# A change to a kernel

A Trainium2 kernel in raw Bass. Each change is traced through the code before it is run; then its result is given, and at the end why.

## The inputs

From the reference program:

~~~python
D_MODEL = 1024
BATCH = 1
SEQ = 512
DEPTH = 1
HEAD_DIM = 64
A_HEADS = D_MODEL // 128
B_HEADS = D_MODEL // 256
C_HEADS = D_MODEL // 256
A_DIM = A_HEADS * HEAD_DIM
B_DIM = B_HEADS * HEAD_DIM
C_DIM = C_HEADS * HEAD_DIM
D_MIX = A_DIM + B_DIM + C_DIM
IN_SPLITS = (A_DIM, A_DIM, A_DIM, A_HEADS, 2 * B_DIM, B_DIM, B_HEADS, B_HEADS, B_DIM, C_DIM, C_DIM, C_DIM, C_DIM)
IN_WIDTH = 3 * A_DIM + A_HEADS + 4 * B_DIM + 2 * B_HEADS + 4 * C_DIM
Q_BLOCK = 128
MLSTM_CHUNK = 64
HGRN_CHUNK = 16
MLSTM_CONV = 4
FFN_CONV = 3
D_FF = ((8 * D_MODEL // 3 + 255) // 256) * 256
EPS = 1e-6
ROPE_THETA = 10000.0
NORM_EPS = 1e-6
DIFF_HEADS = 4
DIFF_HEAD_DIM = 64
DIFF_V_DIM = 2 * DIFF_HEAD_DIM
DIFF_WIDTH = DIFF_HEADS * DIFF_V_DIM
DIFF_QK_COLS = DIFF_HEADS * 2 * DIFF_HEAD_DIM
MLA_HEADS = 4
MLA_NOPE = 128
MLA_ROPE = 64
MLA_V = 128
MLA_Q_RANK = 384
MLA_KV_RANK = 256
MLA_WIDTH = MLA_HEADS * MLA_V
IN_COLS = sum(SPLIT_SIZES)
_drawn_inputs = setup_inputs
def setup_inputs(seed=0):
    out = dict(first_inputs(seed))
    for name, value in second_inputs(seed + 1).items():
        if name != "x":
            out[name + "_2"] = value
    return out
def setup_inputs(seed=0):
    import zlib
    import numpy as np
    out = dict(_drawn_inputs(seed))
    spreads = {}
    factors = {'a_q_g': 5.184,
     'a_k_g': 5.099,
     'out_g': 4.174,
     'norm_ffn_g': 4.647,
     'ffn_conv_b': 4.396,
     'norm_in_2': 3.403,
     'diff_lambda_q1_2': 43.584,
     'diff_lambda_q2_2': 8.0,
     'diff_lambda_k2_2': 8.0,
     'diff_subln_2': 22.538,
     'mla_q_norm_2': 8.0,
     'mla_kv_norm_2': 8.0,
     'diff_lambda_k1_2': 8.0}
    for name, (base, spread) in spreads.items():
        noise = np.random.default_rng([zlib.crc32(name.encode()), seed]).standard_normal(out[name].shape)
        drawn = base * np.exp(spread * noise) if base else spread * noise
        out[name] = __import__('jax').numpy.asarray(drawn.astype(out[name].dtype))
    for name, factor in factors.items():
        out[name] = (out[name] * factor).astype(out[name].dtype)
    return out
~~~

## The kernel

This version passes the check below. Parts that the changes do not touch are left out, as marked.

~~~python
from contextlib import ExitStack
import numpy as np
import concourse.bass as bass
from concourse import mybir
F32 = mybir.dt.float32
F32R = mybir.dt.float32r
BF16 = mybir.dt.bfloat16
I32 = mybir.dt.int32
ACT = mybir.ActivationFunctionType
ALU = mybir.AluOpType
AX = mybir.AxisListType
P = 128
T = 512
NB = T // P
D = 1024
KD = D // P
HD = 64
AH, BH, CH = 8, 4, 4
# ... lines 19 to 48 left out
NCC = sum(n for _, n in CCOL.values())
# ... lines 50 to 53 left out
        at, n = CCOL[name]
# ... lines 55 to 71 left out
def two_blocks(nc, xt_d, w_in_d, b_in_d, w_gate_d, w_out_d, w_up_d, w_down_d, pos_d, w_in2_d, lam_d, w_uq_d, w_ukv_d,
               w_pd_d, w_pm_d, w_out2_d, g_fin_d, par_d, con_d, out_d):
    ctx = ExitStack()
    with ctx:
        base = 1152
        def sb(name, shape, dt, kib):
            return nc.alloc_sbuf_tensor_at(name, shape, dt, offset=base + int(round(kib * KIB)))
# ... lines 79 to 84 left out
        act_step, dve_step = (sem(n) for n in ("act_step", "dve_step"))
# ... lines 86 to 90 left out
        gate_ln, gate_m, gate_rows, gate_cols, negC_ready = (
            sem(n) for n in ("gate_ln", "gate_m", "gate_rows", "gate_cols", "negC_ready"))
        hg_a, hg_a_used, hg_q, hg_att_s, hg_kdT_mm, hg_kdT_s = (
            sem(n) for n in ("hg_a", "hg_a_used", "hg_q", "hg_att_s", "hg_kdT_mm", "hg_kdT_s"))
        hg_kd, hg_cross_mm, hg_sc, hg_u_mm, hg_u_s, hg_scan, hg_rep_mm, hg_dm, hg_in_mm, hg_o_mm, hg_n, hg_done = (
            sem(n) for n in ("hg_kd", "hg_cross_mm", "hg_sc", "hg_u_mm", "hg_u_s", "hg_scan", "hg_rep_mm", "hg_dm", "hg_in_mm", "hg_o_mm", "hg_n", "hg_done"))
        nrm_sq, nrm_mm, nrm_rs, nrm_done, qk_done = (sem(n) for n in ("nrm_sq", "nrm_mm", "nrm_rs", "nrm_done", "qk_done"))
        conv_b, qkB_ready, ml_m_mm, ml_w, ml_e, ml_s_mm, ml_p, ml_o_mm, ml_o_s = (
            sem(n) for n in ("conv_b", "qkB_ready", "ml_m_mm", "ml_w", "ml_e", "ml_s_mm", "ml_p", "ml_o_mm", "ml_o_s"))
# ... lines 100 to 112 left out
        lat_sq, lat_rs, lat_t, lat_hi, lat_lo = (sem(n) for n in ("lat_sq", "lat_rs", "lat_t", "lat_hi", "lat_lo"))
# ... lines 114 to 127 left out
        con = sb("con", [P, NCC], F32, 96)
        par = sb("par", [P, NPC], F32, 100.25)
        small = sb("small", [P, 296], F32, 101.25)
        selb = sb("selb", [P, 8], BF16, 102.4375)
        identb = sb("identb", [P, P], BF16, 102.5)
        maskb = sb("maskb", [P, P], BF16, 102.75)
        M = 104
# ... lines 135 to 148 left out
        qkB = sb("qkB", [P, 4, T], F32, M + 60.25)
# ... lines 150 to 156 left out
        bias_t = sb("bias_t", [P, 1024], F32, M + 96.75)
        gz = sb("gz", [96, T], F32, M + 100.75)
        g1 = sb("g1", [96, T], F32, M + 102.75)
        g2 = sb("g2", [96, T], F32, M + 104.75)
# ... lines 161 to 167 stand in the diff
        Dm = [sb(f"Dm{i}", [P, NB, P], F32, M + (80.75, 82.75, 86.75, 6)[i]) for i in range(4)]
        attS = sb("attS", [P, T], F32, M + 84.75)
        PM = [sb(f"PM{i}", [P, 1280], F32, M + 5 * i) for i in range(2)]
        Oh = sb("Oh", [P, NB, HD + 1], F32, M + 12)
        onB = sb("onB", [P, NB, BH, HD], F32, M + 14)
        sqB = sb("sqB", [P, NB, BH, HD], F32, M + 18)
        Pf = [sb(f"Pf{i}", [P, T], F32, M + (52, 54, 66, 68)[i]) for i in range(4)]
        PTs = [sb(f"PTs{i}", [P, T], F32, M + 56 + 2 * i) for i in range(2)]
        on = sb("on", [P, AH, HD], F32, M + 60)
# ... lines 177 to 209 left out
        qn = sb("qn", [P, 4, T], F32, M + 26)
        kn = sb("kn", [P, 4, T], F32, M + 34)
        mv = sb("mv", [P, NB, T], F32, M + 42)
        qr = sb("qr", [P, 2, T], F32, M + 108)
# ... lines 214 to 230 left out
        bank = [ctx.enter_context(nc.psum_tensor(f"bank{i}", [P, T], F32)) for i in range(6)]
# ... lines 232 to 247 left out
        colB = sm(32)
# ... lines 249 to 275 left out
        tiles = []
        tile_at = {}
        last_use = {}
        def tile(name, of=None):
# ... lines 280 to 293 left out
        order = []
        def stage(*s):
            order.append(s)
# ... lines 297 to 309 left out
        for kind, at in (("a_q", OFF_AQ), ("a_k", OFF_AK), ("a_v", OFF_AV)):
            for i in range(2):
                in_chunk(f"{kind}{i}", at + 256 * i)
        def in_tile(kind, i, of):
            if (kind, i) in tile_at:
                last_use[chunk_of[of]] = tile_at[kind, i]
            else:
                tile((kind, i), of)
            stage(kind, i)
        begun = {}
        def begin(kind, i, until):
            if (kind, i) not in begun:
                tile((kind, i))
            stage("begin", kind, i, begun.get((kind, i), 0), until)
            begun[kind, i] = until
# ... lines 325 to 328 left out
        def first_half(kind, i, of):
            begin(kind, i, 1 if kind in ("c_i", "b_v", "a_v") else KD // 2)
        def two_halves(kind, i, of, between=(), after=()):
# ... lines 332 to 380 left out
        for kind, i, of in (("c_i", 0, "c_i"), ("c_i", 1, "c_i"), ("b_qk", 0, "b_qk0"), ("b_qk", 1, "b_qk0"),
# ... lines 382 to 386 left out
            in_tile(kind, i, of)
# ... lines 388 to 391 left out
                stage("conv", 0)
            if (kind, i) == ("c_g", 0):
                stage("conv", 1)
        each("hg_keys", 1, 2)
# ... lines 396 to 408 stand in the diff
        in_tile("b_o", 1, "b_o")
        stage("conv", 3)
        first_half("b_v", 0, "b_v")
        each("hg_u", 0, 1)
        stage("conv_act")
        stage("hg_in", 0)
        each("hg_scan", 0, 1)
        in_tile("b_v", 0, "b_v")
        first_half("b_v", 1, "b_v")
        stage("hg_o", 0)
# ... lines 419 to 464 stand in the diff
            chunk(f"wo_a{half}", k_out[:, 0:4, 512 * half:512 * half + 512])
        fox = [(qb, h) for qb in range(NB) for h in range(AH)]
        def attention(name, heads, norm, fill_at):
            n = NB * heads
            for u in range(n + 8):
# ... lines 470 to 482 left out
                for late, kind in enumerate(steps, 4 if name == "fox" else 3):
                    qb = (u - late) // heads
                    if (u - late) % heads == heads - 1 and 0 <= qb < NB:
                        if kind == norm:
                            tile((norm, qb))
                        stage(kind, qb)
                for f in fill_at.get(u, []):
                    if f[0] in no_tile:
                        stage(*f)
                    elif len(f) == 3 and isinstance(f[2], int):
                        begin(*f)
                    elif len(f) == 3:
                        in_tile(*f)
# ... lines 496 to 507 stand in the diff
            14: [("wo_b", 2, 4)], 15: wo_b(2),
            16: [("wo_b", 3, 2)], 18: [("wo_b", 3, 4)], 19: wo_b(3), 20: [("wo_b", 4, 2)], 22: [("wo_b", 4, 4)], 23: wo_b(4),
            24: [("wo_b", 5, 2), ("w_later", WO_A)], 25: [("lo", 2)], 27: [("lo", 2)], 28: [("wo_b", 5, 4)], 30: wo_b(5), 32: [("w_later", WO_A + 1)], 33: [("lo", 2)], 34: [("wo_b", 6, 2), ("lo", 2)], 35: [("wo_b", 6, 4)],
            36: wo_b(6) + [("wo_b", 7, 2), ("wo_b", 7, 4)], 37: wo_b(7), 39: [("hold_lo", False)]})
        begin("wo_a", 0, 1)
        begin("wo_a", 1, 1)
        for j in range(KD):
            if j < 2:
                begin("wo_a", j, 2)
# ... lines 517 to 556 left out
        for kind, at in (("dq", OFF_DQ), ("dk", OFF_DK)):
# ... lines 558 to 562 left out
        for kind, at in (("dv", OFF_DV), ("dg", OFF_DG)):
# ... lines 564 to 605 left out
        def rest_of(kind, i):
            of = {"kr": "cq1", "qn": "uqn", "qr": "uqr", "kn": "ukv", "mv": "ukv"}.get(kind, f"{kind}{i // 2}")
            return (kind, i, LAT_OF[i] if kind == "lat" else of)
        def steps_of(*names):
            for name in names:
                for k in range(1, KD):
                    yield (*name, k)
                yield rest_of(*name)
        gates = steps_of(*(("dg", i) for i in range(4)), ("gd", 0), ("gd", 1))
        fill = {}
        for u, n in enumerate((6, 4, 4, 4, 4, 4, 6, 8, 2, 2, 2, 2, 0, 0, 0, 0)):
            fill[u] = [next(gates) for _ in range(n)]
# ... lines 618 to 626 stand in the diff
        in_tile("mg", 0, "mg0")
        in_tile("mv", 2, "ukv")
        in_tile("mv", 3, "ukv")
        in_tile("mg", 1, "mg0")
# ... lines 631 to 636 left out
        fill = {}
# ... lines 638 to 659 left out
        planned, order = order, []
        by_hand = {s[1] for s in planned if s[0] in ("w_first", "w_later")}
        due = {}
        at = 0
        for c in range(FIRST, len(chunks)):
            if c not in by_hand:
# ... lines 666 to 673 stand in the diff
            if s[0] == "lo" and not late:
                continue
            if s[0] == "lo":
                c = late[0][1]
                half = chunks[c][2] // 2
                if len(s) == 1:
                    order.append(late.pop(0))
                elif len(late[0]) == 2:
                    order.append(("w_lo", c, 0, half))
# ... lines 683 to 686 left out
            if s[0] == "w_later":
                order.append(("w_hi", s[1]))
                late.append(("w_lo", s[1]))
                continue
            if s[0] == "w_first":
                order += [("w_hi", s[1]), ("w_lo", s[1])]
                continue
            order.append(s)
            drained = s[0] != "begin" and s in tile_at
            if drained and not held:
# ... lines 697 to 706 stand in the diff
        for c, (name, parts, n) in enumerate(chunks):
            landed.append((landed[c - 2] if c >= 2 else 0) + 16 * sum(len(sources) for _, _, _, sources in parts))
        def wait_split(engine, c):
            engine.wait_ge(w_lo_done, c + 1)
        z_at = {}
        for s in order:
# ... lines 713 to 724 left out
        def at_ring(name):
            return EARLY.get(name, ring[tile_at[name] % 2])
        def v3(ap, b):
            return ap.rearrange("p (a b) -> p a b", b=b)
        def nslot(i, j):
            return (j + KD // 2) % KD if i == 0 else j
# ... lines 731 to 738 stand in the diff
            return bank[u % 2]
        def out_bank(name, qb):
            return bank[4 if name == "dif" else 3 + qb % 2]
        def att_bank(n):
# ... lines 743 to 749 left out
        def _(sp):
            x_k = xt_d.rearrange("(k p) t -> p k t", p=P)
            def weights_in(c):
                name, parts, n = chunks[c]
                for at, nk, w, sources in parts:
                    dst = raw[c % 2][:, at:at + nk * w].rearrange("p (k n) -> p k n", k=nk)
                    col = 0
                    for src in sources:
                        sp.dma_start(dst[:, :, col:col + src.shape[2]], src).then_inc(raw_in[c % 2], 16)
# ... lines 759 to 766 left out
            sp.dma_start(con[:, 0:2 * P + 1], con_d[:, 0:2 * P + 1]).then_inc(con_in, 16)
            sp.dma_start(par[:, KD:], par_d[:, KD:]).then_inc(par_in, 16)
            for c, (name, parts, n) in enumerate(chunks):
# ... lines 770 to 772 left out
                if c == 2:
                    sp.dma_start(con[:, 2 * P + 1:], con_d[:, 2 * P + 1:]).then_inc(rest_in, 16)
# ... lines 775 to 778 left out
                if name == "wo_b1":
                    sp.wait_ge(tile_done, upto(("yb", 1)))
# ... lines 781 to 792 left out
        def _(pe):
# ... lines 794 to 839 left out
            for s in order:
# ... lines 841 to 857 left out
                elif kind == "gate_cols":
                    pe.wait_ge(gate_rows, 2)
                    pe.wait_ge(hg_dm, 4)
# ... lines 861 to 911 left out
                elif kind == "hg_in":
                    p = s[1]
                    pe.wait_ge(hg_dm, 4)
# ... lines 915 to 931 left out
                elif kind in ("hg_y", "qk_norm"):
                    n = s[1] + (2 if kind == "qk_norm" else 0)
                    pe.wait_ge(nrm_sq, n + 1)
                    if n == 0:
                        pe.wait_ge(hg_u_s, 4)
                    else:
                        pe.wait_ge(nrm_rs, n)
                    pe.matmul(nrm_bank(n)[:], cc("blk"), scr[n % 2][:], start=True, stop=True).then_inc(nrm_mm, 1)
# ... lines 940 to 966 stand in the diff
                        for b in range(tb + 1):
                            at = SEG[b] + (tb - b) * P
                            mm = pe.matmul(bank[3][:, 65 * tb:65 * tb + 65], PM[h % 2][:, at:at + P], bv[:, b, h, :],
                                           start=(b == 0), stop=(b == tb))
                    mm.then_inc(ml_o_mm, 1)
                elif kind == "yb":
                    p = s[1]
                    out = open_bank(("yb", p))
# ... lines 975 to 978 left out
                elif kind == "fox_s":
                    u = s[1]
                    qb, h = fox[u]
                    n = (qb + 1) * P
# ... lines 983 to 992 stand in the diff
                        pe.wait_ge(fox_e, u)
                    for e in range(2):
                        r = slice(64 * e, 64 * e + 64)
                        pe.matmul(bank[e][:, 0:n], qT[r, h // 2, qb * P:qb * P + P], kT[r, h // 2, 0:n], start=True, stop=False)
                    for e in range(2):
                        pe.matmul(bank[e][:, 0:n], selb[:, h + e:h + e + 1].broadcast_to([P, P]), negB[:, 0:n], start=False, stop=False)
                        pe.matmul(bank[e][:, qb * P:n], identb[:], maskb[:], start=False, stop=True).then_inc(fox_s_mm, 1)
                elif kind == "fox_t":
# ... lines 1001 to 1006 stand in the diff
                        mm = pe.transpose(bank[2 + u % 2][:, b * P:b * P + P], Pf[u % 4][:, b * P:b * P + P], ident)
                    mm.then_inc(fox_t_mm, 1)
                elif kind == "fox_v":
# ... lines 1010 to 1014 left out
                    if qb % 2 == 0 and h % 4 == 0:
                        of = ("a_v", 2 * (h // 4) + qb // 2)
                        pe.wait_ge(bank_free(of), drains(of))
# ... lines 1018 to 1031 left out
                elif kind == "begin" and s[1] in ("a_v", "b_v", "c_i"):
                    of = f"a_v{s[2] // 2}" if s[1] == "a_v" else s[1]
# ... lines 1034 to 1131 left out
                elif kind in ("qn", "qr", "kn"):
# ... lines 1133 to 1146 left out
                    product(out[:], [(w, (latH[first + k][:], latL[first + k][:])) for k, w in enumerate(st)]).then_inc(tile_done, 1)
                elif kind == "mv":
# ... lines 1149 to 1151 left out
                    of = [w.rearrange("p k (h n) -> p k h n", h=4) for w in (wh, wl)]
# ... lines 1153 to 1255 left out
        def _(act):
            steps = [0]
            def step():
                steps[0] += 1
                return steps[0]
# ... lines 1261 to 1271 left out
            for s in order:
# ... lines 1273 to 1343 left out
                elif kind in ("hg_sq", "qk_sq"):
# ... lines 1345 to 1354 left out
                    else:
                        src = (qT if i < 4 else kT)[:, i % 4, :]
                        of = ("a_q" if i < 4 else "a_k", i % 4)
# ... lines 1358 to 1368 left out
                elif kind == "ml_m":
                    h = s[1]
                    for b in range(NB):
                        act.wait_ge(ml_w, 4 * h + b + 1)
                        seg = PM[h % 2][:, SEG[b]:SEG[b] + T - P * b]
# ... lines 1374 to 1402 left out
                elif kind == "y_split":
# ... lines 1404 to 1406 left out
                    if i >= 2:
                        act.wait_ge(bank_free(("yb", i - 2)), drains(("yb", i - 2)))
                    A(yH[:, i, :], (cg if i < 2 else bo)[:, i % 2, :], ACT.Identity).then_inc(ys_hi, 1)
                elif kind == "n_sq":
                    i, j = s[1:]
                    src = ("wo_a", j) if i == 0 else ("down", 1, j)
                    act.wait_ge(bank_free(src), drains(src))
# ... lines 1414 to 1512 left out
                elif kind == "lat_norm":
# ... lines 1514 to 1517 left out
                    else:
                        act.wait_ge(lat_t, 3)
# ... lines 1520 to 1522 left out
                elif kind == "lat_t":
                    n = s[1]
                    act.wait_ge(lat_t, n + 1)
                    A(latH[n][:], lat[n][:], ACT.Identity).then_inc(lat_hi, 1)
                elif kind in ("qn", "kn"):
                    act.wait_ge(tile_done, upto(s))
                    A((qn if kind == "qn" else kn)[:, s[1], :], at_ring(s)[:], ACT.Identity,
                      scale=MLA_SCALE if kind == "qn" else 1.0).then_inc(bank_free(s), 1)
# ... lines 1531 to 1539 left out
                elif kind in ("gd_act", "gm_act"):
                    i = s[1]
                    of = (kind[:2], i)
                    act.wait_ge(bank_free(of), drains(of))
# ... lines 1544 to 1578 left out
        def _(dve):
            steps = [0]
            def step():
                steps[0] += 1
                return steps[0]
            TT, TS, STT, CP = dve.tensor_tensor, dve.tensor_scalar, dve.scalar_tensor_tensor, dve.tensor_copy
# ... lines 1585 to 1589 left out
            for s in order:
# ... lines 1591 to 1599 left out
                elif kind == "x":
# ... lines 1601 to 1604 left out
                    STT(hL[:, k, :], xin[:, k, :], pc("g_mix", k), hH[:, k, :].bitcast(F32), ALU.mult, ALU.subtract).then_inc(x_lo, 1)
# ... lines 1606 to 1617 left out
                elif kind == "gates":
                    dve.wait_ge(tile_done, upto(s))
                    TT(gz[:], at_ring(s)[0:96, :], rsx[0:96, :], ALU.mult).then_inc(bank_free(s), 1)
# ... lines 1621 to 1625 left out
                elif kind == "x_col":
                    dve.wait_ge(x_col, 1)
                    CP(rs_xcol, bank[4][:, 0:NB]).then_inc(dve_step, 1)
                    dve.wait_ge(dve_step, step())
                elif kind == "x_rs":
                    dve.wait_ge(par_in, 16)
                    TT(lbd, pc("lb", 0, 2), pc("lb", 0, 2), ALU.subtract).then_inc(lb_d, 1)
                    TS(nbcf, pc("b_cf", 0, 2), -1.0, None, ALU.mult).then_inc(nbcf_ready, 1)
                elif kind == "params":
                    dve.wait_ge(rest_in, 80)
                    TS(gq8, pc("g_aq"), HD ** -0.5, None, ALU.mult).then_inc(dve_step, 1)
                    dve.wait_ge(dve_step, step())
                    TS(gsub, pc("g_sub"), 1.0 - LAMBDA_INIT, None, ALU.mult).then_inc(dve_step, 1)
                    dve.wait_ge(dve_step, step())
                    CP(identb[:], cc("ident")).then_inc(mask_ready, 1)
                    CP(maskb[:], cc("neg")).then_inc(mask_ready, 1)
                    CP(selb[:], cc("sel")).then_inc(mask_ready, 1)
# ... lines 1643 to 1647 left out
                    TT(lb, lbp, lbp, ALU.subtract).then_inc(dve_step, 1)
                    dve.wait_ge(dve_step, step())
                    TS(lb, lb, 0.0, None, ALU.max).then_inc(dve_step, 1)
                    dve.wait_ge(dve_step, step())
                    TS(lb1, lb, -1.0, 1.0, ALU.mult, ALU.add).then_inc(dve_step, 1)
                    dve.wait_ge(dve_step, step())
                elif kind == "hg_begin":
                    for p in range(2):
                        dve.wait_ge(z_in, z_at["c_f", p])
                        dve.wait_ge(z_in, z_at["c_q", p])
                        TS(cf[:, p], cf[:, p], lb1[:, p:p + 1], lb[:, p:p + 1], ALU.mult, ALU.add).then_inc(dve_step, 1)
                        dve.wait_ge(dve_step, step())
                        TS(ck[:, p], ck[:, p], lb1[:, p:p + 1], None, ALU.mult).then_inc(dve_step, 1)
# ... lines 1661 to 1673 left out
                elif kind == "b_v":
                    i = s[1]
                    if i == 0:
                        dve.memset(bv[:, :, :, HD:HD + 1], 1.0).then_inc(dve_step, 1)
# ... lines 1678 to 1692 left out
                elif kind == "gate_math":
                    dve.wait_ge(gate_ln, 1)
                    STT(g2[:], gz[:], 0.0, g1[:], ALU.min, ALU.subtract).then_inc(dve_step, 1)
# ... lines 1696 to 1698 left out
                    dve.tensor_tensor_scan(g3[:], g1[:], g2[:], 0.0, ALU.mult, ALU.add).then_inc(dve_step, 1)
                    dve.wait_ge(dve_step, step())
                    CP(g3[32:36, :], g3[64:68, :]).then_inc(dve_step, 1)
                    dve.wait_ge(dve_step, step())
                    TT(gz[32:36, :], gz[32:36, :], g3[32:36, :], ALU.subtract).then_inc(dve_step, 1)
                    dve.wait_ge(dve_step, step())
                    dve.tensor_tensor_scan(g2[32:36, :], g1[32:36, :], gz[32:36, :], -3e38, ALU.mult, ALU.max).then_inc(dve_step, 1)
                    dve.wait_ge(dve_step, step())
                    CP(g1[32:36, :], gz[32:36, :]).then_inc(dve_step, 1)
                    dve.wait_ge(dve_step, step())
# ... lines 1709 to 1730 stand in the diff
                    if n >= 4:
                        dve.wait_ge(hg_a_used, n - 3)
                    if n == 2:
# ... lines 1734 to 1739 left out
                    TT(Ab[n % 4][:].rearrange("p h (c t) -> p (h c) t", t=LC)[:, :, t0:], q64[:, :, t0:LC],
                       k64[:, :, j:j + 1].broadcast_to([P, 64, LC - t0]), ALU.mult).then_inc(hg_a, 1)
# ... lines 1742 to 1752 left out
                elif kind == "hg_keys":
# ... lines 1754 to 1758 left out
                    if c == 1:
                        dve.wait_ge(hg_q, 1)
                        CP(to[:, :, 0:1], own[:, :, 0:1]).then_inc(hg_kd, 1)
                    elif c == 2:
                        TT(to[:, :, 0:1], own[:, :, 0:1], after(1, 1), ALU.mult).then_inc(hg_kd, 1)
                        CP(to[:, :, 1:2], own[:, :, 1:2]).then_inc(hg_kd, 1)
                    elif c == 3:
# ... lines 1766 to 1768 left out
                        CP(to[:, :, 2:3], own[:, :, 2:3]).then_inc(hg_kd, 1)
# ... lines 1770 to 1772 left out
                elif kind == "hg_scale":
                    dve.wait_ge(hg_cross_mm, 3)
                    dve.wait_ge(hg_kd, 6)
                    for c in range(1, SPAN // LC):
                        to = spans(cq[:])[:, :, c]
                        TT(to, to, spans(cq[:])[:, :, c - 1, LC:LC + 1].broadcast_to([P, 2 * NS, LC + 1]), ALU.mult).then_inc(hg_sc, 1)
# ... lines 1779 to 1782 left out
                elif kind == "hg_dm":
                    n = s[1]
                    dve.wait_ge(hg_cross_mm, 3)
                    TT(Dm[n][:], v3(att_bank(n)[:], P), cc("chunk").unsqueeze(1).broadcast_to([P, NB, P]), ALU.mult).then_inc(hg_dm, 1)
                elif kind == "hg_scan":
                    p = s[1]
                    last = cq[:, p, :, LC:LC + 1].rearrange("q (m c) o -> q c o m", c=4)[:, 3]
                    CP(Gx[p][:], last.broadcast_to([P, HD, NS])).then_inc(dve_step, 1)
                    dve.wait_ge(dve_step, step())
                    dve.wait_ge(hg_u_s, 2 * (p + 1))
# ... lines 1793 to 1795 left out
                elif kind == "hg_y":
# ... lines 1797 to 1802 left out
                    STT(cg[:, p, :], scr[p][:], pc("g_out", 6 + p), cg[:, p, :], ALU.mult, ALU.mult).then_inc(nrm_done, 1)
                    dve.wait_ge(nrm_done, p + 1)
                    dve.engine_nop().then_inc(hg_done, 1)
                elif kind == "conv":
# ... lines 1807 to 1811 left out
                    TS(qkB[:, t, :], bqk[:, t, 0:T], pc("w_bconv", t), None, ALU.mult).then_inc(dve_step, 1)
# ... lines 1813 to 1819 left out
                elif kind == "ml_m":
                    h = s[1]
                    dve.wait_ge(ml_m_mm, h + 1)
                    if h >= 2:
# ... lines 1824 to 1842 stand in the diff
                    CP(Oh[:].rearrange("p b e -> p (b e)"), bank[3][:, 0:260]).then_inc(ml_o_s, 1)
                    dve.wait_ge(ml_o_s, h + 1)
                    den = Oh[:, :, HD:HD + 1].rearrange("p b o -> p (b o)")
                    STT(denB, den, -1.0, den, ALU.mult, ALU.max).then_inc(dve_step, 1)
                    dve.wait_ge(dve_step, step())
                    em = colB[:, 16:32].rearrange("p (b h) -> p b h", h=4)[:, :, h:h + 1].rearrange("p b o -> p (b o)")
# ... lines 1849 to 1852 left out
                    TT(onB[:, :, h, :], Oh[:, :, 0:HD], wide(recB, HD), ALU.mult).then_inc(dve_step, 1)
                    dve.wait_ge(dve_step, step())
                elif kind == "qk_norm":
# ... lines 1856 to 1858 left out
                    STT(dst, dst, gq8 if i < 4 else pc("g_ak"), scr[i % 2][:], ALU.mult, ALU.mult).then_inc(nrm_done, 1)
                    dve.wait_ge(nrm_done, i + 3)
                    dve.engine_nop().then_inc(qk_done, 1)
                elif kind == "yb_norm":
# ... lines 1863 to 1868 left out
                    TS(msB, msB, 1.0 / HD, EPS, ALU.mult, ALU.add).then_inc(yb_var, 1)
                    dve.wait_ge(yb_rs, 1)
                    TT(o16, o16, wide(rsB, HD), ALU.mult).then_inc(yb_n, 1)
                elif kind == "yb":
                    p = s[1]
                    dve.wait_ge(tile_done, upto(s))
                    STT(bo[:, p, :], at_ring(s)[:], pc("g_out", 4 + p), bo[:, p, :], ALU.mult, ALU.mult).then_inc(bank_free(s), 1)
# ... lines 1876 to 1881 left out
                elif kind == "fox_t":
# ... lines 1883 to 1888 left out
                    CP(PTs[u % 2][:, 0:n], bank[2 + u % 2][:, 0:n]).then_inc(fox_pt, 1)
                elif kind == "ya_n":
# ... lines 1891 to 1896 left out
                    TT(on[:], v3(bank[4 + qb % 2][:], HD), wide(recA, HD), ALU.mult).then_inc(fox_o_free, 1)
                elif kind == "ya_v":
# ... lines 1899 to 1901 left out
                    TS(msA, msA, 1.0 / HD, EPS, ALU.mult, ALU.add).then_inc(ya_var, 1)
                elif kind == "ya_s":
                    dve.wait_ge(ya_rs, s[1] + 1)
                    TT(on[:], on[:], wide(rsA, HD), ALU.mult).then_inc(ya_n, 1)
# ... lines 1906 to 1939 left out
                elif kind == "n_split":
                    i, j = s[1:]
                    src = ("wo_a", j) if i == 0 else ("down", 1, j)
                    dve.wait_ge(bank_free(src), drains(src))
                    dve.wait_ge(n_hi, KD * i + j + 1)
                    at = nslot(i, j)
                    STT(hL[:, at, :], xT[:, j, :], pc(("g_ffn", "g_in2")[i], j), hH[:, at, :].bitcast(F32),
                        ALU.mult, ALU.subtract).then_inc(n_lo, 1)
                elif kind in ("gate", "up"):
# ... lines 1949 to 1964 left out
                    TS(dst[:], z[:, 0:T], pc("w_fconv", g + i), pc("b_fconv", g + i), ALU.mult, ALU.add).then_inc(dve_step, 1)
                    dve.wait_ge(dve_step, step())
                    STT(dst[:], z[:, 1:T + 1], pc("w_fconv", 44 + g + i), dst[:], ALU.mult, ALU.add).then_inc(dve_step, 1)
                    dve.wait_ge(dve_step, step())
                    STT(dst[:], z[:, 2:T + 2], pc("w_fconv", 88 + g + i), dst[:], ALU.mult, ALU.add).then_inc(
# ... lines 1970 to 1988 left out
                elif kind == "rope_tables":
# ... lines 1990 to 1995 left out
                    if which == 0:
                        dve.wait_ge(pos_in, 16)
                        CP(angT[:], posI[:]).then_inc(dve_step, 1)
                        dve.wait_ge(dve_step, step())
                        TS(angT[:], angT[:], cc("freq"), None, ALU.mult).then_inc(dve_step, 1)
                        dve.wait_ge(dve_step, step())
                        TS(cosT[:], angT[:], 1.0 / two_pi, magic, ALU.mult, ALU.add).then_inc(dve_step, 1)
                        dve.wait_ge(dve_step, step())
                    else:
                        dve.wait_ge(sin_ready, 1)
                        TS(sinT[:], sinT[:], cc("sign"), None, ALU.mult).then_inc(dve_step, 1)
                        dve.wait_ge(dve_step, step())
                        TS(sqn[0][:], angT[:], 1.0 / two_pi, 0.25, ALU.mult, ALU.add).then_inc(dve_step, 1)
                        dve.wait_ge(dve_step, step())
                        TS(sqn[0][:], sqn[0][:], magic, None, ALU.add).then_inc(dve_step, 1)
                        dve.wait_ge(dve_step, step())
                    TS(turn[:], turn[:], -magic, None, ALU.add).then_inc(dve_step, 1)
                    dve.wait_ge(dve_step, step())
                    dst = rotT if which == 0 else angT
                    src = angT
                    for part in parts:
                        STT(dst[:], turn[:], -part, src[:], ALU.mult, ALU.add).then_inc(dve_step, 1)
                        dve.wait_ge(dve_step, step())
                        src = dst
                    if which == 1:
                        TS(dst[:], dst[:], cc("halfpi"), None, ALU.add).then_inc(dve_step, 1)
                        dve.wait_ge(dve_step, step())
                    TS(dst[:], dst[:], 3.1415925, -3.1415925, ALU.min, ALU.max).then_inc(rot_ready, 1)
                    dve.wait_ge(rot_ready, which + 1)
                elif kind == "lam":
# ... lines 2026 to 2031 left out
                    TT(nlam, lame[:, 1:2], lame[:, 0:1], ALU.subtract).then_inc(dve_step, 1)
                    dve.wait_ge(dve_step, step())
                    TS(nlam, nlam, -LAMBDA_INIT, None, ALU.add).then_inc(lam_done, 1)
                    dve.wait_ge(lam_done, 1)
                    dve.wait_ge(cos_ready, 1)
                elif kind in ("dq", "dk", "qr_rot", "kr"):
# ... lines 2038 to 2050 left out
                    STT(dst, at_ring(s)[:], sc, c[:], ALU.mult, ALU.mult).then_inc(bank_free(s), 1)
                    STT(zs[n % 2][:], zs[n % 2][:], sc, sn[:], ALU.mult, ALU.mult).then_inc(dve_step, 1)
# ... lines 2053 to 2055 left out
                elif kind == "mv":
                    dve.wait_ge(tile_done, upto(s))
                    CP(mv[:, s[1], :], at_ring(s)[:]).then_inc(bank_free(s), 1)
                elif kind == "rs_col":
                    dve.wait_ge(col_mm, 1)
                    CP(rs_col, bank[5][:, 0:NB]).then_inc(dve_step, 1)
# ... lines 2062 to 2091 left out
                elif kind == "dif_c":
# ... lines 2093 to 2100 left out
                    TS(w, r0, rc, nlam, ALU.mult, ALU.mult).then_inc(dve_step, 1)
                    dve.wait_ge(dve_step, step())
                    a, b = P2[2 * (u % 2)], P2[2 * (u % 2) + 1]
                    STT(a[:, 0:n], b[:, 0:n], w, a[:, 0:n], ALU.mult, ALU.add).then_inc(dif_c, 1)
# ... lines 2105 to 2110 left out
                elif kind == "mla_t":
# ... lines 2112 to 2117 left out
                    CP(PT2[u % 2][:, 0:n], bank[(2, 5)[u % 2]][:, 0:n]).then_inc(mla_pt, 1)
# ... lines 2119 to 2132 left out
                elif kind in ("yd", "ym"):
# ... lines 2134 to 2138 left out
                    if kind == "yd":
                        STT(yt2[:], v3(at_ring(s)[:], P), gsub, gate[:, :, t], ALU.mult, ALU.mult).then_inc(bank_free(s), 1)
# ... lines 2141 to 2159 left out
                elif kind in ("pd", "pm"):
# ... lines 2161 to 2164 left out
                    src = sgd[i % 4] if kind == "pd" else sgm[i % 2]
# ... lines 2166 to 2203 left out
def kernel(**inputs):
# ... lines 2205 to 2212 left out
        at, n = PCOL[name]
# ... lines 2214 to 2218 left out
    for name, at, n in (("b_aq", OFF_AQ, 512), ("b_ak", OFF_AK, 512), ("b_bqk", OFF_BQK, 512), ("b_bo", OFF_BO, 256),
                        ("b_cq", OFF_CQ, 256), ("b_cf", OFF_CF, 256), ("b_cg", OFF_CG, 256)):
# ... lines 2221 to 2231 left out
    for row, at, n in ((0, OFF_AF, AH), (32, OFF_BI, BH), (64, OFF_BF, BH)):
# ... lines 2233 to 2242 left out
    for name, v in send:
        v = _np.ascontiguousarray(v)
        arrays[f"in_{name}"] = v
        args.append(nc.dram_tensor(f"in_{name}", v.shape, _mybir.dt.from_np(v.dtype), kind="ExternalInput").ap())
    args.append(nc.dram_tensor("out_0", (T, D), F32, kind="ExternalOutput").ap())
# ... lines 2248 to 2250 left out
~~~

## The check

Each version is built for the chip and then run in the instruction-level simulator with its race detector on. The run must end, and the outputs must be finite and agree with the reference within bounds. A version can fail by a data race, a semaphore race, a deadlock, NaN or inf, wrong values, a read of memory that it has not written, or a refusal by the build. The simulator fills memory that was never written with NaN and refuses most reads of bytes that still belong to an earlier tile. The race detector takes semaphore waits and drains, with what follows from them, as order. Queue order serves between TensorE's matmuls and transposes, except in the row-tile case below; on another engine it does not order a compute instruction's write after an earlier compute instruction's read, whatever the distance. It also counts as data races, when nothing orders them, two engines on one PSUM bank and 32-partition quadrant, reads included; two matmuls from different row tiles of one tiling mode into one bank and quadrant; and two Pool instructions in which different Q7 cores both read or both write the same 16 partitions, the cores being counted from each operand's start partition. A wait on an engine's compute instruction covers its earlier compute instructions. Most reads of SBUF or PSUM bytes last written under another tensor's name are refused, padding included.

## Change 1, to the kernel above

~~~diff
--- before.py
+++ after.py
@@ -161,7 +161,7 @@
         g3 = sb("g3", [96, T], F32, M + 106.75)
         negC = sb("negC", [8, T], F32, M + 108.75)
         negB = sb("negB", [P, T], BF16, M + 110.75)
-        negT = sb("negT", [8, T], BF16, M + 111.75)
+        negT = sb("negT", [36, T], BF16, M + 111.75)
         scr = [sb(f"scr{i}", [P, T], F32, M + 113.75 + 2 * i) for i in range(2)]
         yH = sb("yH", [P, 4, T], F32R, M + 76.5)
         yL = sb("yL", [P, 4, T], F32R, M + 84.5)
@@ -396,13 +396,14 @@
         stage("hg_att_out")
         first_half("b_o", 0, "b_o")
         stage("hg_rep")
+        begin("b_o", 0, 6)
         stage("hg_cross", 1)
         each("hg_keys", 3, 4)
+        in_tile("b_o", 0, "b_o")
         stage("hg_cross", 2)
-        in_tile("b_o", 0, "b_o")
-        stage("hg_cross", 3)
         stage("conv", 2)
         first_half("b_o", 1, "b_o")
+        stage("hg_cross", 3)
         each("hg_kdT", 0, 1)
         stage("hg_scale")
         each("hg_dm", 0, 1, 2, 3)
@@ -419,46 +420,61 @@
         stage("hg_sq", 0)
         stage("gate_math")
         in_tile("b_v", 1, "b_v")
+        stage("ml_rows")
         first_half("a_q", 0, "a_q0")
         stage("hg_y", 0)
         in_tile("a_q", 0, "a_q0")
         first_half("a_q", 1, "a_q0")
         stage("hg_in", 1)
         stage("gate_exp")
+        stage("hold_hi", True)
         in_tile("a_q", 1, "a_q0")
         stage("hg_o", 1)
         stage("hg_sq", 1)
+        stage("hold_hi", False)
+        stage("hold_lo", True)
+        stage("hold_hi", True)
         first_half("a_q", 2, "a_q1")
         stage("gate_cols")
+        stage("ml_m", 0)
         stage("hg_y", 1)
         in_tile("a_q", 2, "a_q1")
         stage("qk_sq", 0)
+        stage("lo", 2)
         def norm(i):
             stage("qk_norm", i)
             if i + 1 < 8:
                 stage("qk_sq", i + 1)
-        for h, (kind, i, of) in enumerate([("a_q", 3, "a_q1")] + [("a_k", i, f"a_k{i // 2}") for i in range(4)]):
+        after_first = {0: [("ml_m", 1)], 1: [("ml_s", 0, 0, 4)], 2: [], 3: [("ml_o", 1)], 4: [("ml_m", 3)]}
+        after_last = {0: [], 1: [("ml_s", 0, 4, 8)], 2: [("ml_o", 0), ("ml_m", 2)], 3: [], 4: [("ml_s", 1, 0, 2)]}
+        for n, (kind, i, of) in enumerate([("a_q", 3, "a_q1")] + [("a_k", i, f"a_k{i // 2}") for i in range(4)]):
             first_half(kind, i, of)
-            if h < BH:
-                stage("ml_m", h)
+            for s in after_first[n]:
+                stage(*s)
             in_tile(kind, i, of)
-            if h >= 1:
-                stage("ml_o", h - 1)
-            if h < BH:
-                stage("ml_s", h)
-                norm(h)
-            if h in (1, 2):
-                stage("y_split", h - 1)
-                stage("y_low", h - 1)
-        norm(4)
+            for s in after_last[n]:
+                stage(*s)
+            norm(n)
+            stage("hold_hi", False)
+            stage("hold_hi", True)
+            if n != 3:
+                stage("lo", 2)
+            if n == 2:
+                stage("lo", 2)
+            if n in (1, 2):
+                stage("y_split", n - 1)
+                stage("y_low", n - 1)
+        first_half("a_v", 0, "a_v0")
+        stage("ml_s", 1, 2, 8)
+        norm(5)
         stage("decay")
-        first_half("a_v", 0, "a_v0")
-        norm(5)
         in_tile("a_v", 0, "a_v0")
+        stage("ml_o", 2)
         norm(6)
-        stage("yb_norm")
+        stage("hold_hi", False)
         first_half("a_v", 2, "a_v1")
         norm(7)
+        stage("hold_lo", False)
         for half in range(2):
             chunk(f"wo_b{half}", k_out[:, 4:8, 512 * half:512 * half + 512])
         for half in range(2):
@@ -496,12 +512,12 @@
                     else:
                         tile(f)
                         stage(*f)
-        no_tile = ("w_later", "y_split", "y_low", "gate_act", "lat_t", "lat_l", "qr_rot", "hold_lo", "lo")
+        no_tile = ("w_later", "y_split", "y_low", "gate_act", "lat_t", "lat_l", "qr_rot", "hold_lo", "lo", "yb_norm", "ml_o")
         def wo_b(*js):
             return [("wo_b", j, f"wo_b{j // 4}") for j in js]
         WO_A = chunk_of["wo_a0"]
         attention("fox", AH, "ya", {
-            1: [("a_v", 2, "a_v1"), ("a_v", 1, 1)], 2: [("a_v", 1, "a_v0"), ("yb", 0), ("y_split", 2)],
+            0: [("ml_o", 3)], 1: [("yb_norm",), ("a_v", 2, "a_v1"), ("a_v", 1, 1)], 2: [("a_v", 1, "a_v0"), ("yb", 0), ("y_split", 2)],
             3: [("y_low", 2), ("yb", 1), ("a_v", 3, 1)], 4: [("y_split", 3), ("y_low", 3), ("a_v", 3, "a_v1"), ("hold_lo", True)],
             5: [("wo_b", 0, 2)], 6: [("wo_b", 0, 4)],
             7: wo_b(0), 8: [("wo_b", 1, 2)], 10: [("wo_b", 1, 4)], 11: wo_b(1), 12: [("wo_b", 2, 2)],
@@ -618,9 +634,11 @@
         fill[7].insert(0, ("gate_act", "dg"))
         assert next(gates, None) is None
         fill[10].append(("hold_lo", True))
+        fill[13].append(("qn", 0, 1))
+        fill[14].append(("qn", 0, 2))
         fill[15].append(rest_of("qn", 0))
         fill.update({
-            16: [rest_of("qr", 0), ("lo",)], 17: [rest_of("qn", 1), ("qr_rot", 0)], 18: [rest_of("qr", 1), rest_of("qn", 2), ("qr_rot", 1)],
+            16: [rest_of("qr", 0), ("lo",)], 17: [rest_of("qr", 1), ("qr_rot", 0), ("qr_rot", 1), rest_of("qn", 1)], 18: [rest_of("qn", 2)],
             19: [rest_of("qn", 3), rest_of("kn", 0), rest_of("kn", 1)],
             20: [rest_of("kn", 2), ("lo",), rest_of("kn", 3)], 22: [rest_of("mv", 0), rest_of("mv", 1), ("lo",), ("hold_lo", False)]})
         attention("dif", 4, "yd", fill)
@@ -666,8 +684,17 @@
                 at = max(at, last_use[c - FIRST])
                 due.setdefault(at, []).append(c)
         late = []
-        held = False
+        waiting = []
+        held = held_hi = False
         for s in planned:
+            if s[0] == "hold_hi":
+                held_hi = s[1]
+                if not held_hi:
+                    for c in waiting:
+                        order.append(("w_hi", c))
+                        late.append(("w_lo", c))
+                    waiting = []
+                continue
             if s[0] == "hold_lo":
                 held = s[1]
                 continue
@@ -697,10 +724,13 @@
                 order += late
                 late = []
             if drained and tile_at[s] in due:
-                for c in due.pop(tile_at[s]):
+                waiting += due.pop(tile_at[s])
+            if drained and waiting and not held_hi:
+                for c in waiting:
                     order.append(("w_hi", c))
                     late.append(("w_lo", c))
-        assert not due and not late
+                waiting = []
+        assert not due and not late and not waiting
         splits = [s[1] for s in order if s[0] == "w_hi"]
         assert splits == sorted(splits) == [s[1] for s in order if s[0] == "w_lo" and s[-1] != chunks[s[1]][2] // 2]
         landed = []
@@ -731,8 +761,12 @@
         def nrm_bank(n):
             return bank[4]
         SEG = (0, 512, 896, 1152)
-        def score(b):
-            return (bank[1][:, 0:T], bank[2][:, 0:T - P], bank[5][:, 0:T - 2 * P], bank[5][:, T - 2 * P:T - P])[b]
+        def row_bank(h):
+            return bank[(5, 0)[h % 2]][:]
+        def score(b, e):
+            return (bank[(1, 2)[e]][:, 0:T], bank[(5, 0)[e]][:, 0:T - P],
+                    bank[3][:, 2 * P * e:2 * P * e + 2 * P], bank[(5, 0)[e]][:, T - P:T])[b]
+        ML_ORDER = ((0, 0), (0, 1), (1, 0), (1, 1), (2, 0), (3, 1), (3, 0), (2, 1))
         def map_bank(u, m):
             return bank[(0, 1, 3)[(2 * u + m) % 3]]
         def mla_bank(u):
@@ -940,27 +974,34 @@
                 elif kind == "ml_m":
                     h = s[1]
                     if h == 0:
+                        pe.wait_ge(hg_dm, 4)
+                        pe.wait_ge(hg_u_s, 4)
+                        pe.wait_ge(negC_ready, 3)
+                    elif h == 1:
                         pe.wait_ge(hg_done, 2)
-                        pe.wait_ge(gate_rows, 2)
                     else:
-                        pe.wait_ge(ml_w, 4 * h)
-                    pe.matmul(bank[0][:], con[32:36, 32 + h:33 + h].broadcast_to([4, P]), g2[32:36, :],
-                              start=True, stop=True).then_inc(ml_m_mm, 1)
+                        pe.wait_ge(ml_p, 8)
+                    pe.matmul(row_bank(h), selb[:, h:h + 1].broadcast_to([P, P]), negB[:], start=True, stop=True).then_inc(ml_m_mm, 1)
                 elif kind == "ml_s":
-                    h = s[1]
-                    r = slice(64 * (h % 2), 64 * (h % 2) + 64)
-                    if h == 0:
+                    q, n0, n1 = s[1:]
+                    if q == 0 and n0 == 0:
                         pe.wait_ge(hg_dm, 4)
                         pe.wait_ge(hg_u_s, 4)
                         pe.wait_ge(qkB_ready, 1)
-                    else:
-                        pe.wait_ge(ml_p, 4 * h)
-                    for b in range(NB):
-                        pe.matmul(score(b), qkB[r, 2 + h // 2, b * P:b * P + P], qkB[r, h // 2, b * P:T],
+                    elif n0 == 0:
+                        pe.wait_ge(ml_p, 8)
+                    for n in range(n0, n1):
+                        b, e = ML_ORDER[n]
+                        if n == 2:
+                            pe.wait_ge(ml_w, 8 * q + 8)
+                        if n == 4 and q == 1:
+                            pe.wait_ge(ml_o_s, 2)
+                        r = slice(64 * e, 64 * e + 64)
+                        pe.matmul(score(b, e), qkB[r, 2 + q, b * P:b * P + P], qkB[r, q, b * P:T],
                                   start=True, stop=True).then_inc(ml_s_mm, 1)
                 elif kind == "ml_o":
                     h = s[1]
-                    pe.wait_ge(ml_p, 4 * h + 4)
+                    pe.wait_ge(ml_p, 8 * (h // 2) + 8)
                     if h >= 1:
                         pe.wait_ge(ml_o_s, h)
                     for tb in range(NB):
@@ -983,10 +1024,9 @@
                     if qb == 0:
                         pe.wait_ge(qk_done, 4 + h // 2 + 1)
                     if u == 0:
-                        pe.wait_ge(negC_ready, 3)
+                        pe.wait_ge(negC_ready, 6)
                         pe.wait_ge(mask_ready, 3)
                         pe.wait_ge(ml_p, 16)
-                        pe.wait_ge(ml_o_s, 4)
                     if u % 2 == 1:
                         continue
                     if u >= 2:
@@ -1001,6 +1041,8 @@
                     u = s[1]
                     qb, h = fox[u]
                     pe.wait_ge(fox_e, u + 1)
+                    if u == 1:
+                        pe.wait_ge(ml_o_s, 4)
                     if u >= 2:
                         pe.wait_ge(fox_pt, u - 1)
                     for b in range(qb + 1):
@@ -1709,22 +1751,36 @@
                     TT(g3[32:36, :], g3[32:36, :], g2[32:36, :], ALU.add).then_inc(gate_m, 1)
                     dve.wait_ge(gate_m, 1)
                     TS(g2[32:36, :], g2[32:36, :], -1.0, None, ALU.mult).then_inc(gate_rows, 1)
+                elif kind == "ml_rows":
+                    rows = slice(32, 36)
+                    dve.memset(negB[:], 0.0).then_inc(dve_step, 1)
+                    dve.wait_ge(gate_rows, 1)
+                    for part in range(3):
+                        src = g2 if part == 0 else gz
+                        dve.wait_ge(dve_step, step())
+                        CP(negT[rows, :], src[rows, :]).then_inc(dve_step, 1)
+                        dve.wait_ge(dve_step, step())
+                        CP(negB[32 * part:32 * part + 4, :], negT[rows, :]).then_inc(negC_ready, 1)
+                        if part < 2:
+                            TT(gz[rows, :], src[rows, :], negT[rows, :], ALU.subtract).then_inc(dve_step, 1)
+                    dve.wait_ge(negC_ready, 3)
                 elif kind == "decay":
                     dve.memset(negB[:], 0.0).then_inc(dve_step, 1)
                     dve.wait_ge(dve_step, step())
                     TS(negC[:], g3[0:8, :], -1.0, None, ALU.mult).then_inc(dve_step, 1)
                     dve.wait_ge(dve_step, step())
                     for part in range(3):
-                        CP(negT[:], negC[:]).then_inc(dve_step, 1)
+                        CP(negT[0:8, :], negC[:]).then_inc(dve_step, 1)
                         dve.wait_ge(dve_step, step())
-                        CP(negB[32 * part:32 * part + 8, :], negT[:]).then_inc(negC_ready, 1)
-                        dve.wait_ge(negC_ready, part + 1)
+                        CP(negB[32 * part:32 * part + 8, :], negT[0:8, :]).then_inc(negC_ready, 1)
+                        dve.wait_ge(negC_ready, part + 4)
                         if part < 2:
-                            TT(negC[:], negC[:], negT[:], ALU.subtract).then_inc(dve_step, 1)
+                            TT(negC[:], negC[:], negT[0:8, :], ALU.subtract).then_inc(dve_step, 1)
                             dve.wait_ge(dve_step, step())
                 elif kind == "gate_cols":
                     dve.wait_ge(gate_cols, 1)
-                    CP(colB, bank[3][:, 0:32])
+                    CP(colB, bank[3][:, 0:32]).then_inc(dve_step, 1)
+                    dve.wait_ge(dve_step, step())
                 elif kind == "hg_att":
                     j = s[1]
                     n = LC - 1 - j
@@ -1824,19 +1880,19 @@
                         dve.wait_ge(ml_o_mm, h - 1)
                     for b in range(NB):
                         w = T - P * b
-                        TS(PM[h % 2][:, SEG[b]:SEG[b] + w], bank[0][:, b * P:T], colB[:, 4 * b + h:4 * b + h + 1], 0.0,
+                        TS(PM[h % 2][:, SEG[b]:SEG[b] + w], row_bank(h)[:, b * P:T], colB[:, 4 * b + h:4 * b + h + 1], 0.0,
                            ALU.add, ALU.min).then_inc(ml_w, 1)
                     for b in range(NB):
                         dve.wait_ge(ml_e, 4 * h + b + 1)
                         TT(PM[h % 2][:, SEG[b]:SEG[b] + P], PM[h % 2][:, SEG[b]:SEG[b] + P], cc("tri"), ALU.mult).then_inc(dve_step, 1)
                         dve.wait_ge(dve_step, step())
                 elif kind == "ml_s":
-                    h = s[1]
-                    for b in range(NB):
-                        w = T - P * b
-                        dve.wait_ge(ml_s_mm, 4 * h + (1, 2, 4, 4)[b])
-                        seg = PM[h % 2][:, SEG[b]:SEG[b] + w]
-                        STT(seg, score(b), HD ** -0.5, seg, ALU.mult, ALU.mult).then_inc(ml_p, 1)
+                    q, n0, n1 = s[1:]
+                    for n in range(n0, n1):
+                        b, e = ML_ORDER[n]
+                        dve.wait_ge(ml_s_mm, 8 * q + n + 1)
+                        seg = PM[e][:, SEG[b]:SEG[b] + T - P * b]
+                        STT(seg, score(b, e), HD ** -0.5, seg, ALU.mult, ALU.mult).then_inc(ml_p, 1)
                 elif kind == "ml_o":
                     h = s[1]
                     dve.wait_ge(ml_o_mm, h + 1)
~~~

### Trace

1. Hunks in order.
 - `negT` grows from 8 to 36 partitions.
 - The `b_o`/`hg_cross` stages are reordered, and `ml_rows`, `hold_hi` and new `lo` placements are added. `ml_m`, `ml_s` and `ml_o` are spread out, with `ml_s` now keyed (q, n0, n1).
 - `no_tile` and the fox fill take in `yb_norm` and `ml_o`. The dif fill moves `qn`/`qr`.
 - The planner gains `waiting`/`held_hi`.
 - `row_bank`, a new `score(b, e)` and `ML_ORDER` appear over banks 0, 1, 2, 3, 5.
 - PE: `ml_m` uses `selb` x `negB`, `ml_s` works on head pairs, and the `fox_s`/`fox_t` waits move.
 - DVE: `ml_rows` is new, and `decay`, `gate_cols`, `ml_m` and `ml_s` change.

2. `negT = sb("negT", [36, T], BF16, M + 111.75)`. Bytes per partition stay 512*2 = 1 KiB, so the extent 111.75 to 112.75 is unchanged and ends before `scr` at 113.75. Only partitions 8 to 35 are new. `ml_rows` writes rows 32:36 before copying them, and `decay` writes rows 0:8. All DVE operands start at partitions 0, 32 or 64, and the copies across quadrants have a single tensor input. The two-input `TT(gz[rows, :], src[rows, :], negT[rows, :])` has all its operands at 32. Legal.

3. `ml_rows` by hand.
 - The memset of `negB` increments `dve_step`. Part 0 waits for that step, copies `g2` to `negT`, waits, copies to `negB[0:4]` (`negC_ready` 1), then writes `gz` = `g2` - `negT` and increments `dve_step`.
 - Part 1 waits for that TT. Does it protect `negT`, which the copy to `negB` reads? The TT follows that copy, and a wait on an engine's compute instruction covers its earlier compute instructions. It does.
 - Part 2 is the same and ends with `negC_ready` at 3. `step()` is called five times against five increments (memset, three `negT` copies, two TTs make six). Counting again: waits are part 0 two, part 1 two, part 2 two, so six against six. Balanced.

4. Is `dve.wait_ge(gate_rows, 1)` sound? DVE increments `gate_rows` once in `gate_math`, yet PE's `gate_cols` waits for 2, so another increment exists on an unprinted line. If ACT's `gate_exp` makes it after `gate_m` only, either increment could meet the value 1, a semaphore race. The waited memset still covers the `g2` write, so the data is safe. The other increment's line is left out, so this remains a possibility, not a finding. Whether `gate_exp` touches `gz` is also not printed.

5. `ml_m` on PE. For h = 0, `selb[:, h:h + 1]` selects rows of `negB`; PE waits `negC_ready` 3. `selb` was written by DVE in `params`; if that stage precedes `ml_rows` the same wait covers it. `decay` later clears `negB`: its memset follows DVE's `ml_m` 3, which waited `ml_m_mm` 4, so PE's last reads are over. `decay` counts from `part + 4`, and fox waits 6. These agree.

6. `ml_s` banks, with `ML_ORDER` = (0,0),(0,1),(1,0),(1,1),(2,0),(3,1),(3,0),(2,1).
 - n0: bank 1. n1: bank 2. n2: bank 5 columns 0:384. n3: bank 0 columns 0:384.
 - n4: bank 3 columns 0:256. n5: bank 0 columns 384:512. n6: bank 5 columns 384:512. n7: bank 3 columns 256:512.
 Columns are disjoint and each output fits its bank. But banks 5, 0 and 3 are each used twice within a pair. All outputs are on 128 partitions, hence all four quadrants.

7. Does anything keep DVE's read of n4 from PE's write of n7?
 - PE waits in the loop are only `if n == 2: pe.wait_ge(ml_w, 8 * q + 8)` and `if n == 4 and q == 1: pe.wait_ge(ml_o_s, 2)`. For q = 0, stage `("ml_s", 0, 4, 8)` issues n4, n5, n6, n7 with no wait at all.
 - DVE at n = 4 does `dve.wait_ge(ml_s_mm, 8 * q + n + 1)`, that is 5, then STT reads `score(2, 0)` in bank 3. The value 5 is reached when n4 completes; n7, which brings 8, is still to come or in flight.
 - So a VectorE read and a TensorE write of bank 3 are unordered. The PSUM page of the Trainium skill says that a collision needs only the same bank and quadrant, at disjoint columns too.
 The removed code waited `(1, 2, 4, 4)[b]`: block 2 waited for 4 because blocks 2 and 3 shared bank 5. That protection is gone.

8. The other pairs. Bank 5: DVE reads n2 after `ml_s_mm` 3, PE writes n6. Bank 0: DVE reads n3 after 4, PE writes n5. For q = 0 the two stages are separated by tile `a_k` 0, whose printed staging gives no wait on `ml_p`; for q = 1, `ml_s` 1, 2, 8 runs n2 to n7 in one stage, and the only wait, `ml_o_s` 2, concerns the heads of the first pair, staged earlier on DVE. So n2/n6, n3/n5 and n4/n7 all stand unordered there.

9. Row tiles: n4 has r = 0:64 and n7 has r = 64:128, both K = 64, both into bank 3 on all quadrants. Queue order does not serve across row tiles of one tiling mode in one bank and quadrant, and no wait stands between them. The TensorE tiling warning on that PSUM page makes software responsible for this. A second conflict in the same bank. The bank 0 pair n3/n5 is e = 1 both, and the bank 5 pair n2/n6 is e = 0 both, so those have queue order between the writes.

10. Remaining places.
 - `ml_o` uses bank 3: h = 0 waits `ml_p` 8, so the pair's reads are over; q = 1's n4 waits `ml_o_s` 2, after head 1's output was copied. Sound.
 - `fox_t` u = 1 uses bank 3 and now waits `ml_o_s` 4; `fox_t` u = 0 uses bank 2, covered by `ml_p` 16.
 - Fill (0) stages `ml_o` 3 before `fox_t`, so no cycle shows. `gate_cols` gains a completed copy into `colB`.
 - The planner asserts `not waiting` at the end; the full order is not printed.

11. Weighing. The unordered bank 3 access in `ml_s` rests on printed lines on both engines and holds on any schedule; the `gate_rows` doubt rests on an unseen line and leaves data safe. The forecast is a data race, a PSUM bank conflict between TensorE's later score matmuls and VectorE's reads, with the row-tile pair n4/n7 beside it.

Verdict before the run: it fails with a data race (chance of passing: 7 in 100).

### Result

The version failed with a data race.

~~~text
PsumBankConflict: PSUM bank conflict (core 0): PE WRITE(bank3) and the earlier PE WRITE(bank3) both use PSUM bank 5, partitions 0-31, and nothing orders them: the earlier instruction is PE instruction #846 and engine PE is only synchronized with PE instructions through #804. PSUM collision: two Tensor Engine matmuls from different row tiles (stationary operands at SBUF partitions 0 and 64, tiling mode 64x128) write the same PSUM bank quadrant (partitions 0-127 and 0-127) without ordering. The PE array runs different row tiles of one tiling mode concurrently; on trn2 this is NRT error 1004 (PSUM_COLLISION) at 4 or more fp32 columns per matmul and silently wrong sums at 1-2 columns.
Prior Instruction I-1421 :  PE Matmult out=[dt.float32@bank3_set:[[512, 128], [1, 256]]] in=[dt.float32@qkB_85_set+256:[[2048, 64], [1, 256]], dt.float32@qkB_85_set+1280:[[2048, 64], [1, 128]]] start_tensor_calc=True stop_tensor_calc=True tile_size=(64, 128) tile_position=(0, 0)  update:S[ml_s_mm]++1
Current Instruction I-1424 :  PE Matmult out=[dt.float32@bank3_set+256:[[512, 128], [1, 256]]] in=[dt.float32@qkB_85_set+131328:[[2048, 64], [1, 256]], dt.float32@qkB_85_set+132352:[[2048, 64], [1, 128]]] start_tensor_calc=True stop_tensor_calc=True tile_size=(64, 128) tile_position=(64, 0)  update:S[ml_s_mm]++1
~~~

## Trying a fix

Step 9 found it: I-1421 is n4 and I-1424 is n7 at q = 0, row tiles 0 and 64, in tensor `bank3`, physical bank 5. Steps 7 and 8 hold for the reads. Repair: `ml_p` waits, `8 * q + 4` at n5 and `8 * q + 5` at n7.

~~~diff
--- before.py
+++ after.py
@@ -997,4 +997,8 @@
                         if n == 4 and q == 1:
                             pe.wait_ge(ml_o_s, 2)
+                        if n == 5:
+                            pe.wait_ge(ml_p, 8 * q + 4)
+                        if n == 7:
+                            pe.wait_ge(ml_p, 8 * q + 5)
                         r = slice(64 * e, 64 * e + 64)
                         pe.matmul(score(b, e), qkB[r, 2 + q, b * P:b * P + P], qkB[r, q, b * P:T],
~~~

The count `8 * q + 5` follows DVE's read of n4, which itself waited for n4's matmul, so both the row-tile pair and the read in `bank3` are ordered. The count `8 * q + 4` covers the reads of n2 and n3 before n6 and n5. DVE needs only five scores to release n7, so no cycle appears inside a stage. The left-out second increment of `gate_rows` and the shifted stages remain the main risks. Chance of passing: 84 in 100.

The patched version read memory that it had not written, or went out of bounds.

~~~text
RuntimeError: Attempt to read data for sbuf tensor yH_103 (id: 60) accessed memory that's potentially conflicting with
  - hidL_130 (line 78, 
~~~

### A second try, on top of the first

The run shows the bank fault gone; another that it hid now shows. The text, cut after `hidL_130 (line 78,`, refuses a read of `yH_103` over bytes also held by `hidL`. The change adds `fill[13].append(("qn", 0, 1))` and `fill[14].append(("qn", 0, 2))`; three fields ending in an integer make them `begin` stages. The printed PE branch for "qn" reads `latH` and `latL` and forms the whole product over `enumerate(st)`, with no resume after a begun part. Likely the left-out PE `begin` branch does not know "qn" and takes `yH`, dead by the dif attention, where `hidL` has since been written. A repair must issue no partial "qn" product; the PE branch is unprinted, so those two lines are the place. `rest_of("qn", 0)` in `fill[15]` then allots the tile and does it whole.

~~~diff
--- before.py
+++ after.py
@@ -635,6 +635,4 @@
         assert next(gates, None) is None
         fill[10].append(("hold_lo", True))
-        fill[13].append(("qn", 0, 1))
-        fill[14].append(("qn", 0, 2))
         fill[15].append(rest_of("qn", 0))
         fill.update({
~~~

Without the two begun parts, "qn" 0 is a single tile at fill 15, with `latH` and `latL` as operands, and `yH` is not read there. The tile order stays the same: "qn" 0 is still allotted before "qr" 0, and the moved `qr_rot` stages follow both "qr" tiles and precede "qn" 1. The risk is that the `begin` branch is unprinted, so the `yH` read may come from elsewhere, or a later fault may follow. Chance of passing: 80 in 100.

The patched version passed the check.

The run confirms that the two `ml_p` waits and the removal of the early "qn" 0 parts pass together; it was not run on a chip. Both faults are cured, and the head pairing stays. Given up are some overlap of n5 and n7 with DVE's reads, and the early start of "qn" 0. That the `begin` branch takes `yH` is a guess at left-out lines. So is "with no resume after a begun part": most of the PE branch for "qn", the making of `st` included, is left out, and only its last line is seen. What the run shows is that the `yH` read goes away with the two added entries. "The tile order stays the same" names the order against "qr" 0; whether a "yd" tile falls between fills 13 and 15 is unprinted.

## Why change 1 failed

The deciding rule, in both the message and the PSUM page of the Trainium skill, is that different row tiles of one tiling mode may not write one bank and quadrant together. In the passing kernel one head used one row slice, and `pe.wait_ge(ml_p, 4 * h)` separated heads. The PSUM page gives error 1004 for such writes at 4 or more columns, here 256.

The second fault falls under another rule: most reads of bytes last written under another tensor's name are refused. A product may be begun early only where the code that issues it knows how to begin that kind and how to resume it. That this was missing for "qn" is inferred, since those lines are left out.

The trace in hindsight. Step 9 decided the first fault: it names the reported pair. Step 11 ranked the DVE read against PE writes ahead of it; the message reports the row-tile pair first.

No step foresaw the second fault. Step 1 lists the dif fill hunk, and no later step checks the two added "qn" entries against the PE branch.

Step 8 is false in "the only wait, `ml_o_s` 2": in `ml_s` 1, 2, 8 PE also waits `ml_w` 16 at n = 2. That wait does not order the pairs.

The DVE/PE collisions of steps 7 and 8 are ordered in the patched version by the `ml_p` waits; they were not run separately. Step 4's doubt rested on a left-out line; the patched version keeps that wait and passes the check.

To carry over. When a change interleaves matmuls from different row tiles, here with operands that start at partitions 0 and 64, list the PSUM bank and quadrants of each output, and find a wait or an explicit drain that orders any two of one tiling mode in one bank and quadrant from different row tiles. Check the reader's semaphore count against later writes to that bank and quadrant too. When a change begins a kind of tile early that was whole before, check that the branch which issues it can begin and resume that kind.
